# A change to a kernel

A Trainium2 kernel in raw Bass. Each change is traced through the code before it is run; then its result is given, and at the end why.

## The inputs

From the reference program:

~~~python
D_MODEL = 1024
BATCH = 1
SEQ = 512
DEPTH = 2
GRID_W = 64
CTX_LEN = 256
EPS = 1e-6
F32 = jnp.float32
A_HEADS = 4
A_HEAD_DIM = 64
A_WIDTH = A_HEADS * A_HEAD_DIM
A_CHUNK = 128
B_HEADS = 8
B_NOPE = 64
B_ROPE = 32
B_QK = B_NOPE + B_ROPE
B_V = 64
B_WIDTH = B_HEADS * B_V
B_Q_RANK = 256
B_KV_RANK = 128
B_QBLOCK = 128
ROPE_THETA = 10000.0
C_HEADS = 4
C_DK = 64
C_DV = 64
C_KWIDTH = C_HEADS * C_DK
C_WIDTH = C_HEADS * C_DV
C_CHUNK = 64
D_MIX = A_WIDTH + B_WIDTH + C_WIDTH
IN_SPLITS = (A_WIDTH, A_WIDTH, B_Q_RANK, B_KV_RANK, B_ROPE, C_KWIDTH, C_KWIDTH, C_KWIDTH, C_WIDTH, C_WIDTH)
D_IN = sum(IN_SPLITS)
SPLIT_IDX = tuple(sum(IN_SPLITS[:i + 1]) for i in range(len(IN_SPLITS) - 1))
P_HEADS = 8
P_KEY_DIM = 256
P_N_KEYS = 128
P_N_EXPERTS = P_N_KEYS * P_N_KEYS
P_TOPK = 16
P_TOKEN_BLOCK = 128
kernel_name = 'hybrid_dit_gmlp_mla_hgrn2_peer'
_drawn_inputs = setup_inputs
def setup_inputs(seed: int = 0) -> dict:
    key = jax.random.key(seed)
    ks = jax.random.split(key, 26)
    def nrm(k, shape, scale=1.0):
        return jax.random.normal(k, shape, dtype=F32) * scale
    def gain(k, shape):
        return 1.0 + 0.02 * jax.random.normal(k, shape, dtype=F32)
    return {
        'x': nrm(ks[0], (BATCH, SEQ, D_MODEL)),
        'c': nrm(ks[1], (BATCH, D_MODEL)),
        'ctx': nrm(ks[2], (BATCH, CTX_LEN, D_MODEL)),
        'c_ctx': nrm(ks[3], (D_MODEL,)),
        'ln1_w': gain(ks[4], (DEPTH, D_MODEL)),
        'ln2_w': gain(ks[5], (DEPTH, D_MODEL)),
        'w_mod': nrm(ks[6], (DEPTH, D_MODEL, 6 * D_MODEL), 0.5 * D_MODEL ** -0.5),
        'b_mod': nrm(ks[7], (DEPTH, 6 * D_MODEL), 0.02),
        'w_in': nrm(ks[8], (DEPTH, D_MODEL, D_IN), D_MODEL ** -0.5),
        'w_out': nrm(ks[9], (DEPTH, D_MIX, D_MODEL), D_MIX ** -0.5),
        'a_norm_w': gain(ks[10], (DEPTH, A_WIDTH)),
        'a_w_s': nrm(ks[11], (DEPTH, A_HEADS, A_CHUNK, A_CHUNK), A_CHUNK ** -0.5),
        'a_b_s': gain(ks[12], (DEPTH, A_HEADS, A_CHUNK)),
        'b_q_norm_w': gain(ks[13], (DEPTH, B_Q_RANK)),
        'b_w_uq': nrm(ks[14], (DEPTH, B_Q_RANK, B_HEADS * B_QK), B_Q_RANK ** -0.5),
        'b_kv_norm_w': gain(ks[15], (DEPTH, B_KV_RANK)),
        'b_w_ukv': nrm(ks[16], (DEPTH, B_KV_RANK, B_HEADS * (B_NOPE + B_V)), B_KV_RANK ** -0.5),
        'b_q_head_norm_w': gain(ks[17], (DEPTH, B_QK)),
        'b_k_head_norm_w': gain(ks[18], (DEPTH, B_QK)),
        'c_lb_logits': nrm(ks[19], (DEPTH, 2, C_KWIDTH)),
        'c_out_norm_w': gain(ks[20], (DEPTH, C_DV)),
        'p_w_q': nrm(ks[21], (DEPTH, D_MODEL, P_HEADS * P_KEY_DIM), D_MODEL ** -0.5),
        'p_sub_keys': nrm(ks[22], (DEPTH, P_HEADS, 2, P_N_KEYS, P_KEY_DIM // 2), (P_KEY_DIM // 2) ** -0.5),
        'p_u': nrm(ks[23], (DEPTH, P_N_EXPERTS, D_MODEL), D_MODEL ** -0.5),
        'p_v': nrm(ks[24], (DEPTH, P_N_EXPERTS, D_MODEL), 1.0),
    }
def setup_inputs(seed=0):
    import zlib
    import numpy as np
    out = dict(_drawn_inputs(seed))
    spreads = {}
    factors = {'a_norm_w': 2.968,
     'a_b_s': 3.076,
     'b_q_norm_w': 7.634,
     'b_kv_norm_w': 4.848,
     'b_q_head_norm_w': 7.867,
     'b_k_head_norm_w': 6.51,
     'c_out_norm_w': 3.658}
    for name, (base, spread) in spreads.items():
        noise = np.random.default_rng([zlib.crc32(name.encode()), seed]).standard_normal(out[name].shape)
        drawn = base * np.exp(spread * noise) if base else spread * noise
        out[name] = __import__('jax').numpy.asarray(drawn.astype(out[name].dtype))
    for name, factor in factors.items():
        out[name] = (out[name] * factor).astype(out[name].dtype)
    return out
~~~

## The kernel

This version passes the check below. Parts that the changes do not touch are left out, as marked.

~~~python
from collections import defaultdict
from contextlib import ExitStack
import numpy as np
import concourse.bass as bass
from concourse import mybir
P = 128
DEPTH = 2
D = 1024
KD = D // P
NCTX, NLAT = 256, 512
T = NCTX + NLAT
NTT = T // P
# ... lines 13 to 19 left out
AX = mybir.AxisListType
# ... lines 21 to 24 left out
LEVELS = (64, 32, 16, 8, 4, 2, 1)
NLB = 7
TB = 32
NTB = T // TB
MOD_TILES = 6 * KD
# ... lines 30 to 61 left out
class Counts:
# ... lines 63 to 67 left out
    def upto(self, sem, k=1):
        self.n[sem] += k
        return self.at(sem, self.n[sem])
    def bank(self, sem):
        return self.n[sem] % 4
    def enter(self, i, rate):
        self.i, self.rate, self.entry = i, rate, dict(self.n)
    def leave(self, count):
        for sem in list(self.n):
# ... lines 77 to 80 left out
def build_program(nc, mod_pairs, mod_tiles, tiles, x_in, consts, params, bmod, cond, arow, aws, bw, keys, lblog, rope, pu0, pu1, pv0, pv1, gates, out):
    sem_ctx = ExitStack()
    def semaphore(name):
        return sem_ctx.enter_context(nc.semaphore(name))
# ... lines 85 to 104 left out
    psum_V_full = semaphore("psum_V_full")
    psum_V_free = semaphore("psum_V_free")
    psum_A_full = semaphore("psum_A_full")
    psum_A_free = semaphore("psum_A_free")
    inputs_landed = semaphore("inputs_landed")
    act_chain = semaphore("act_chain")
    pool_chain = semaphore("pool_chain")
    dve_chain = semaphore("dve_chain")
# ... lines 113 to 116 left out
    mod_added = semaphore("mod_added")
# ... lines 118 to 140 left out
    lvl_raw = semaphore("lvl_raw")
    lvl_exp = semaphore("lvl_exp")
    qk_ready = semaphore("qk_ready")
    att_ready = semaphore("att_ready")
    att_used = semaphore("att_used")
    unit_passed = semaphore("unit_passed")
    o_raw = semaphore("o_raw")
    osq_ready = semaphore("osq_ready")
    o_root = semaphore("o_root")
    a_done = semaphore("a_done")
    c_done = semaphore("c_done")
    bw_landed = semaphore("bw_landed")
    bsq_ready = semaphore("bsq_ready")
    b_root = semaphore("b_root")
# ... lines 155 to 181 left out
    at = [((nc.sbuf_base + 31) // 32) * 32]
    def place(name, shape, dt=F32, offset=None):
        size = int(np.prod(shape[1:])) * 4
        if offset is None:
            offset = at[0]
            at[0] += (size + 31) // 32 * 32
        return nc.alloc_sbuf_tensor_at(name, shape, dt, offset=offset)
    xT = place("xT", [P, KD, T])
    raw = place("raw", [P, RAW, D])
    SH = at[0]
# ... lines 192 to 199 left out
    modA = place("modA", [P, DEPTH, 2, KD, 2])
    par = place("par", [P, DEPTH, NPAR])
    bm = place("bm", [P, DEPTH * MOD_TILES])
    lb = place("lb", [P, 8, 4])
    c_raw = place("c_raw", [P, KD, 2])
    small = place("small", [P, 160])
    first_key = place("first_key", [P, 4, 2])
    RB = at[0]
    assert RB + 75520 <= nc.sbuf_usable_end, (RB + 75520, nc.sbuf_usable_end)
    def in_r(name, offset, shape, dt=F32):
        assert offset + int(np.prod(shape[1:])) * 4 <= nc.sbuf_usable_end - RB, name
        return place(name, shape, dt, RB + offset)
    o = [0]
    def const(w):
        o[0] += w
# ... lines 215 to 221 stand in the diff
    a_bias = in_r("a_bias", 73472, [P, 2, P])
    a_norm = in_r("a_norm", 74496, [P, 256])
    mod_w = in_r("mod_w", 0, [P, MOD_SLOTS, 2, KD, P])
    sq = in_r("sq", 0, [P, 2, T])
# ... lines 226 to 231 left out
    krx = in_r("krx", 21504, [P, 2, T])
    ci = in_r("ci", 27648, [P, NTT, 256])
    cq = in_r("cq", 33792, [P, 2, T])
    lf = in_r("lf", 39936, [P, 4, T])
# ... lines 236 to 243 stand in the diff
    vn = place("vn", [P, NTT, 256], F32, HL + 6144)
# ... lines 245 to 254 stand in the diff
    bc = in_r("bc", 27648, [P, 4, T])
    vt = in_r("vt", 39936, [P, NTT, BH * BV])
    qn = in_r("qn", 52224, [P, 2, T])
# ... lines 258 to 261 left out
    q_raw = place("q_raw", [P, T], F32, HL)
    q_rot = place("q_rot", [P, T], F32, HL + 3072)
    k_raw = place("k_raw", [P, T], F32, HL + 6144)
    h_rt = place("h_rt", [P, 2, T], F32, HL + 9216)
    b_rt = place("b_rt", [P, 2, T], F32, HL + 9216)
    probs = place("probs", [P, 2, T], F32, HL + 15360)
    ptA = place("ptA", [P, T], F32, HL + 21504)
# ... lines 269 to 301 left out
    psV = nc.alloc_psum_tensor("psV", [P, 4, 512], F32)
    psA = nc.alloc_psum_tensor("psA", [P, 4, 512], F32)
    IN0 = [l * LAYER_TILES for l in range(DEPTH)]
# ... lines 305 to 310 left out
    chunk_f = list(range(NTT))
    chunk_b = [1, 0] + list(range(NTT - 1, 1, -1))
    def recurrence_units(l):
        return [(hp, s, tt, tt == (s + n) // P - 1) for hp in range(2) for s, n, _ in segs_of(l, False)
                for tt in range(s // P, (s + n) // P)]
    def pick(l, u):
        part, j = PASSES[l][u // PICKS]
        return part, j, u % PICKS
    block = sem_ctx.enter_context(nc.Block())
    score_bank = [[] for _ in range(DEPTH)]
    front_bank = []
    @block.tensor
    def _(pe):
        seen = Counts()
        tile_n = [0]
        passed = [0]
        def mm(out_, lhsT, rhs, start, stop, last=False):
            ins = nc.tensor.matmul(out_, lhsT, rhs, start=start, stop=stop)
            if passed[0] and not last:
                ins.then_inc(tile_passed, passed[0])
                passed[0] = 0
            return ins
# ... lines 333 to 365 left out
        def sum_rows(segs, matrix, src, steps=1, rows=P):
            f = seen.bank(psum_A_free)
            pe.wait_ge(psum_A_free, seen.upto(psum_A_free, 2))
            for b, (s, n, _) in enumerate(segs):
                for k in range(steps):
                    ins = mm(psA[0:rows, f + b, 0:n], matrix, src(k)[:, s:s + n], k == 0, k == steps - 1,
                             last=k == steps - 1)
            ins.then_inc(psum_A_full, 2)
        def modulation():
# ... lines 375 to 382 left out
            ins.then_inc(psum_V_full, 4)
        def norm(l, which):
# ... lines 385 to 387 left out
            for k in range(KD):
                pe.wait_ge(sq_ready, seen.upto(sq_ready))
                for b, (s, n, _) in enumerate(segs):
                    ins = mm(psA[:, f + b, 0:n], ones, sq[:, k % 2, s:s + n], k == 0, k == KD - 1,
                             last=b == len(segs) - 1)
# ... lines 393 to 401 left out
        def in_projection(l):
            own, both = segs_of(l, False), segs_of(l, True)
            for t in range(IN_TILES):
                if t < 14:
                    feature_tile("A", both if t in (4, 5) or 8 <= t < 12 else own)
                else:
                    token_tile(own if t < 16 else both)
        def gated_mlp(l):
# ... lines 410 to 412 left out
            for hp in range(2):
# ... lines 414 to 422 left out
                ins.then_inc(psum_V_full, 2)
        def hgrn(l):
            own = segs_of(l, False)
# ... lines 426 to 442 left out
            for i in range(NTT - 1):
                f = seen.bank(psum_V_free)
                pe.wait_ge(psum_V_free, seen.upto(psum_V_free, 2))
                for d in range(2):
                    c = (chunk_f, chunk_b)[d][i]
                    for t in range(2):
                        dt = 2 * d + t
                        ins = mm(psV[:, f, dt * P:(dt + 1) * P], khT[:, c, dt], ci[:, c, t * P:(t + 1) * P],
                                 True, True, last=dt == 3)
                ins.then_inc(psum_V_full, 2)
            pe.wait_ge(qexp_ready, seen.upto(qexp_ready))
# ... lines 454 to 477 stand in the diff
                own_tokens = slice(tt * P, (tt + 1) * P)
                o_ = psA[:, fo, t * P:(t + 1) * P]
                ins = mm(o_, states[:, hp, tt], lf[:, hp, own_tokens], True, False, last=True)
# ... lines 481 to 497 stand in the diff
            pe.sem_inc(unit_passed, 1)
            for u, (_, s, tt, _) in enumerate(units):
                if u + 1 < len(units):
                    scores(u + 1)
                if tt == s // P:
                    fo = seen.bank(psum_A_free)
                    pe.wait_ge(psum_A_free, seen.upto(psum_A_free, 2))
                output(u, fo)
            if l == 0:
                pe.wait_ge(mod_added, 1)
            for hp in range(2):
                pe.wait_ge(osq_ready, seen.upto(osq_ready))
                sum_rows(own, bones, lambda k: o_sq)
        def attention(l):
            own, both = segs_of(l, False), segs_of(l, True)
            pe.wait_ge(c_done, seen.upto(c_done))
            pe.wait_ge(bw_landed, seen.upto(bw_landed, 16))
            pe.wait_ge(bsq_ready, seen.upto(bsq_ready, 2))
            sum_rows(own, ones, lambda k: b_sq[:, k], 2)
            sum_rows(both, ones, lambda k: b_sq[:, 2])
            pe.wait_ge(bn_ready, seen.upto(bn_ready))
            for tt in range(NTT):
                f = seen.bank(psum_A_free)
                pe.wait_ge(psum_A_free, seen.upto(psum_A_free, 1))
                mm(psA[:, f, :], bkv[:, tt * P:(tt + 1) * P], ukv[:, 512:1024], True, True, last=True)\
# ... lines 523 to 564 left out
            def values(h, u, s, n, q, fo):
                pe.wait_ge(pt_ready, seen.upto(pt_ready))
                nt = NTT if s else NCTX // P
                end = (q + 1) * P == n
# ... lines 569 to 571 left out
                if end:
                    ins.then_inc(psum_V_full, 1)
            units = [(s, n, q) for s, n, _ in own for q in range(n // P)]
# ... lines 575 to 584 left out
            def attend(h):
                fo = {}
# ... lines 587 to 603 left out
                if l == 0:
                    modulate(h, [per_head - 1])
                    pe.wait_ge(mod_passed, MOD_FRONT + (h + 1) * per_head)
                    pe.sem_inc(psum_V_full, 1)
# ... lines 608 to 615 left out
                feature_tile("V", segs_of(l, False))
        def route(l):
            segs = segs_of(l, False)
            pe.wait_ge(keys_landed, seen.upto(keys_landed, 16))
            def score(t):
# ... lines 621 to 627 left out
                ins.then_inc(psum_V_full, 2)
            for t in range(WQ_TILES):
                feature_tile("A", segs)
# ... lines 631 to 633 left out
            for tt in GATHERED[l]:
                f = seen.bank(psum_A_free)
                pe.wait_ge(psum_A_free, seen.upto(psum_A_free, 2))
                for k in range(KD):
                    o_ = psA[:, f + k // 4, (k % 4) * P:(k % 4 + 1) * P]
# ... lines 639 to 661 left out
            if l == 0:
                modulate(MOD_NEXT - mod_done[0])
                pe.wait_ge(mod_passed, MOD_LATER)
                pe.sem_inc(psum_V_full, 2)
        def build_gates(l):
            tb0, tb1 = gate_blocks(l)
            assert not passed[0]
            with pe.Fori(0, (tb1 - tb0) // 2) as i:
                seen.enter(i, {oh_ready: 2 * GROUPS, oh_first: 2 * GROUPS, psum_A_free: 2 * GROUPS})
                for g in range(2 * GROUPS):
# ... lines 672 to 675 left out
                    for j in range(4):
                        ins = mm(psA[:, f, j * P:(j + 1) * P], onehot[:, g % 4, 1, j], onehot[:, g % 4, 0, j], True, True,
                                 last=True)
# ... lines 679 to 757 left out
    def _(sp):
        seen = Counts()
# ... lines 760 to 814 left out
    def _(pool):
        seen = Counts()
# ... lines 817 to 827 left out
        for l in range(DEPTH):
# ... lines 829 to 842 left out
            def first_one_hots(i, last):
                for g in range(2 * GROUPS):
                    pool.wait_ge(oh_passed, seen.at(oh_passed, base + g - 2 + (2 * GROUPS * steps if last else 0)))
                    pool.wait_ge(pool_chain, seen.upto(pool_chain))
                    if not last:
                        t = i * (2 * TB) + (tb0 * TB + 4 * (g + 1) + 2)
                        nc.gpsimd.tensor_copy(first_key[:, (g + 1) % 4], idxT[:, 0, bass.ds(t, 2)]).then_inc(pool_chain, 1)
# ... lines 850 to 885 left out
        pool.wait_ge(x_ready, seen.upto(x_ready, 1 + 2 * DEPTH))
# ... lines 887 to 889 left out
    def _(act):
        seen = Counts()
        seen.n[psum_A_free] = 4
        A = nc.scalar.activation
        splits = [0]
        def split_to(end):
            while splits[0] < end:
# ... lines 897 to 901 left out
                A(split_hi[:, n % SPLIT].rearrange("p k n -> p (k n)"), raw[:, n % RAW, :], ACT.Copy).then_inc(hi_done, 1)
# ... lines 903 to 905 left out
        def norm(l, which):
# ... lines 907 to 919 left out
            A(root[:, t0:T], root[:, t0:T], ACT.Exp, scale=-0.5).then_inc(root_ready, 1)
# ... lines 921 to 933 left out
        def in_projection(l):
            own = segs_of(l, False)
            both = segs_of(l, True)
            for t in range(IN_TILES):
# ... lines 938 to 956 left out
                else:
                    dst = (av, ci)[(t - 14) // 2]
                    c0 = (t % 2) * P
# ... lines 960 to 965 left out
            act.sem_inc(proj_ready, 1)
        def gated_mlp(l):
# ... lines 968 to 971 left out
            A(small[:, 24:48], small[:, 0:24], ACT.Ln, bias=EPS_COL, scale=1.0 / 64).then_inc(act_chain, 1)
            act.wait_ge(act_chain, seen.upto(act_chain))
            A(small[:, 24:48], small[:, 24:48], ACT.Exp, scale=-0.5).then_inc(a_root, 1)
            act.wait_ge(a_root, seen.upto(a_root))
        def hgrn(l):
            own = segs_of(l, False)
# ... lines 978 to 981 left out
            A(lf[:], lf[:], ACT.Exp, scale=-1.0).then_inc(e_exp, 1)
            act.wait_ge(e_exp, seen.upto(e_exp))
            for tt in range(NTT):
                f = seen.bank(psum_A_full)
                act.wait_ge(psum_A_full, seen.upto(psum_A_full, 2))
                A(khT[:, tt].rearrange("p d n -> p (d n)"), psA[:, f, :], ACT.Copy).then_inc(psum_A_free, 2)
                act.wait_ge(psum_A_free, seen.upto(psum_A_free, 2))
            act.sem_inc(khT_ready, 1)
# ... lines 990 to 1000 stand in the diff
            for u, (hp, s, tt, end) in enumerate(units):
                if u + 1 < len(units):
                    decays(u + 1)
                if end:
                    f = seen.bank(psum_A_full)
                    act.wait_ge(psum_A_full, seen.upto(psum_A_full, 2))
                    n = (tt + 1) * P - s
                    A(mixF[:, 6 + hp, s:s + n], psA[:, f, 0:n], ACT.Copy).then_inc(psum_A_free, 2)
                    act.wait_ge(psum_A_free, seen.upto(psum_A_free, 2))
            t0 = own[-1][0]
            for hp in range(2):
                if hp:
                    act.wait_ge(o_raw, seen.upto(o_raw))
                A(o_sq[:, t0:T], mixF[:, 6 + hp, t0:T], ACT.Square).then_inc(osq_ready, 1)
                act.wait_ge(osq_ready, seen.upto(osq_ready))
                f = seen.bank(psum_A_full)
                act.wait_ge(psum_A_full, seen.upto(psum_A_full, 2))
                for b, (s, n, _) in enumerate(own):
                    ins = A(o_rt[:, s:s + n], psA[:, f + b, 0:n], ACT.Ln, bias=EPS_COL, scale=1.0 / 64)
                ins.then_inc(psum_A_free, 2)
                act.wait_ge(psum_A_free, seen.upto(psum_A_free, 2))
                A(o_rt[:, t0:T], o_rt[:, t0:T], ACT.Exp, scale=-0.5).then_inc(o_root, 1)
                act.wait_ge(o_root, seen.upto(o_root))
        def attention(l):
            own, both = segs_of(l, False), segs_of(l, True)
            t0 = own[-1][0]
# ... lines 1027 to 1039 left out
            A(b_rt[:, 1], b_rt[:, 1], ACT.Exp, scale=-0.5).then_inc(b_root, 1)
            act.wait_ge(b_root, seen.upto(b_root))
            for tt in range(NTT):
                f = seen.bank(psum_A_full)
                act.wait_ge(psum_A_full, seen.upto(psum_A_full, 1))
                A(vt[:, tt, :], psA[:, f, :], ACT.Copy).then_inc(psum_A_free, 1)
                act.wait_ge(psum_A_free, seen.upto(psum_A_free, 1))
            act.sem_inc(v_ready, 1)
# ... lines 1048 to 1051 left out
            def project(h, part):
                if part == 0 and h:
                    act.wait_ge(head_ready, seen.upto(head_ready))
                for s, n, _ in own[0:1] if part == 0 else own[1:] if part == 1 else ():
# ... lines 1056 to 1059 left out
                    A(q_rot[64:96, s:s + n], psA[64:96, f + 1, 0:n], ACT.Copy).then_inc(psum_A_free, 2)
                    act.wait_ge(psum_A_free, seen.upto(psum_A_free, 2))
                if part == 1:
# ... lines 1063 to 1069 left out
                    act.sem_inc(headsq, 1)
                if part == 2:
# ... lines 1072 to 1084 left out
                    A(h_rt[0:BQK, 1], h_rt[0:BQK, 1], ACT.Exp, scale=-0.5).then_inc(head_root, 1)
                    act.wait_ge(head_root, seen.upto(head_root))
            units = [(s, n, q) for s, n, _ in own for q in range(n // P)]
            def evacuate(u, nkeys):
                f = seen.bank(psum_A_full)
                act.wait_ge(psum_A_full, seen.upto(psum_A_full, 2))
                A(pts[u % 2][:, 0:nkeys], pair(f)[:, 0:nkeys], ACT.Copy).then_inc(psum_A_free, 2)
                act.wait_ge(psum_A_free, seen.upto(psum_A_free, 2))
                act.sem_inc(pt_ready, 1)
            u = [0]
            def exponent(i):
# ... lines 1096 to 1104 left out
                A(dst, src, ACT.Exp, bias=small[:, 48 + b:49 + b], accum_out=small[:, 50 + b:51 + b]).then_inc(psum_A_free, 2)
                act.wait_ge(psum_A_free, seen.upto(psum_A_free, 2))
                act.sem_inc(exp_done, 1)
# ... lines 1108 to 1130 left out
        def route(l):
            segs = segs_of(l, False)
            for t in range(WQ_TILES):
# ... lines 1134 to 1136 left out
                copy_pair(f, segs, ACT.Copy, q_hp[:, t % 2]).then_inc(psum_A_free, 2)
                act.wait_ge(psum_A_free, seen.upto(psum_A_free, 2))
                act.sem_inc(q_ready, 1)
            for j in range(len(GATHERED[l])):
                f = seen.bank(psum_A_full)
                act.wait_ge(psum_A_full, seen.upto(psum_A_full, 2))
                A(h_tok[:, :, j * P:(j + 1) * P], psA[:, f:f + 2, :].rearrange("p b (k t) -> p (b k) t", t=P),
                  ACT.Copy).then_inc(psum_A_free, 2)
                act.wait_ge(psum_A_free, seen.upto(psum_A_free, 2))
            act.sem_inc(htok_ready, 1)
            for tt in route_order(l):
                act.wait_ge(cand_raw, seen.upto(cand_raw))
                A(best[:], best[:], ACT.Exp).then_inc(cand_exp, 1)
# ... lines 1150 to 1154 left out
                A(idxT[:, :, tt * P:(tt + 1) * P],
                                psA[:, f, 0:384].rearrange("p (j t) -> p j t", j=3), ACT.Copy).then_inc(psum_A_free, 1)
                act.wait_ge(psum_A_free, seen.upto(psum_A_free, 1))
                act.sem_inc(sel_copied, 1)
# ... lines 1159 to 1162 left out
        def build_gates(l):
            tb0, tb1 = gate_blocks(l)
            with act.Fori(0, (tb1 - tb0) // 2) as i:
                seen.enter(i, {psum_A_full: 2 * GROUPS, psum_A_free: 2 * GROUPS, g_stored[0]: 16, g_stored[1]: 16})
                for b in range(2):
# ... lines 1168 to 1175 left out
                    act.sem_inc(gates_full, 1)
            seen.leave((tb1 - tb0) // 2)
        def experts(l):
# ... lines 1179 to 1184 left out
            def high(c, s):
                act.wait_ge(product_ready, seen.upto(product_ready))
                A(W_hi[:, s % 2, c, 0:n], gel[:, c, 0:n], ACT.Copy).then_inc(whi_ready, 1)
# ... lines 1188 to 1211 left out
        for b in range(2):
            act.sem_inc(g_stored[b], 16)
# ... lines 1214 to 1219 left out
        A(lb[:, 3:5, :], lb[:, 3:5, :], ACT.Exp).then_inc(lb_exp, 1)
# ... lines 1221 to 1239 left out
    def _(dve):
        seen = Counts()
        seen.n[psum_V_free] = 4
        V = nc.vector
        splits = [0]
        def split_one():
# ... lines 1246 to 1251 left out
            V.tensor_tensor(split_lo[:, n % SPLIT].rearrange("p k n -> p (k n)"), raw[:, n % RAW, :],
                            split_hi[:, n % SPLIT].rearrange("p k n -> p (k n)").bitcast(F32), ALU.subtract).then_inc(lo_done, 1)
# ... lines 1254 to 1278 left out
        def gated_mlp(l):
            t0 = 0 if l < DEPTH - 1 else NCTX // P
            dve.wait_ge(av_squared, seen.upto(av_squared))
            V.tensor_reduce(small[:, 4 * t0:24], av_sq[:, t0:].rearrange("p t (h c) -> p (t h) c", c=64), AX.X, ALU.add).then_inc(a_sums, 1)
# ... lines 1283 to 1285 left out
            V.tensor_tensor(v4, av[:, t0:].rearrange("p t (h c) -> p (t h) c", c=64),
                                     small[:, 24 + 4 * t0:48].unsqueeze(2).broadcast_to([P, 24 - 4 * t0, 64]), ALU.mult).then_inc(dve_chain, 1)
            dve.wait_ge(dve_chain, seen.upto(dve_chain))
            dve.wait_ge(aw_landed, seen.upto(aw_landed, 48))
            V.tensor_tensor(vn[:, t0:], vn[:, t0:], a_norm[:].unsqueeze(1).broadcast_to([P, NTT - t0, 256]), ALU.mult).then_inc(vn_ready, 1)
            dve.wait_ge(vn_ready, seen.upto(vn_ready))
            segs = segs_of(l, False)
            for hp in range(2):
                f = seen.bank(psum_V_full)
                dve.wait_ge(psum_V_full, seen.upto(psum_V_full, 2))
# ... lines 1296 to 1302 left out
            V.tensor_tensor(mixF[:, 0:2, t0:T], mixF[:, 0:2, t0:T], au[:, :, t0:T], ALU.mult).then_inc(dve_chain, 1)
            dve.wait_ge(dve_chain, seen.upto(dve_chain))
            dve.sem_inc(a_done, 1)
        def hgrn(l):
            own = segs_of(l, False)
# ... lines 1308 to 1316 left out
            for dt in range(4):
                if dt < 2:
                    ins = V.tensor_tensor_scan(cb[:, dt], resets[:, 0:T], lf[:, dt], 0.0, ALU.mult, ALU.add)
                else:
                    ins = V.tensor_tensor_scan(cb[:, dt, ::-1], resets[:, 1:T + 1][:, ::-1], lf[:, dt, ::-1], 0.0,
                                               ALU.mult, ALU.add)
            ins.then_inc(dve_chain, 1)
            dve.wait_ge(dve_chain, seen.upto(dve_chain))
            for dt in range(4):
                b4 = cb[:, dt].rearrange("p (c t) -> p c t", t=P)
                end = b4[:, :, P - 1:P] if dt < 2 else b4[:, :, 0:1]
                ins = V.tensor_tensor(lf[:, dt].rearrange("p (c t) -> p c t", t=P), b4,
                                      end.broadcast_to([P, NTT, P]), ALU.subtract)
            ins.then_inc(e_raw, 1)
            dve.wait_ge(e_raw, seen.upto(e_raw))
# ... lines 1332 to 1337 stand in the diff
                col = P - 1 if d == 0 else 0
                ins = V.tensor_copy(small[:, 52 + 12 * d:64 + 12 * d].rearrange("p (a c) -> p a c", a=2),
                                    lf[:, 2 * d:2 * d + 2, col::P])
            ins.then_inc(dve_chain, 1)
            dve.wait_ge(dve_chain, seen.upto(dve_chain))
            t0 = own[-1][0]
            for d in range(2):
                ins = V.tensor_tensor(lf[:, 2 * d:2 * d + 2, t0:T], lf[:, 2 * d:2 * d + 2, t0:T], cq[:, :, t0:T], ALU.mult)
# ... lines 1346 to 1348 left out
            for i in range(NTT - 1):
                f = seen.bank(psum_V_full)
                dve.wait_ge(psum_V_full, seen.upto(psum_V_full, 2))
                for d in range(2):
                    order = chunk_f if d == 0 else chunk_b
                    c, nxt = order[i], order[i + 1]
                    for t in range(2):
                        dt = 2 * d + t
                        for r in (slice(0, 64), slice(64, 128)):
                            ins = V.scalar_tensor_tensor(
                                states[r, dt, nxt, r], states[r, dt, c, r], small[r, 52 + 6 * dt + c:53 + 6 * dt + c],
                                psV[r, f, dt * P + r.start:dt * P + r.stop], ALU.mult, ALU.add)
                ins.then_inc(psum_V_free, 2)
                dve.wait_ge(psum_V_free, seen.upto(psum_V_free, 2))
            dve.sem_inc(state_ready, 1)
# ... lines 1364 to 1409 stand in the diff
                dve.wait_ge(mod_passed, MOD_FRONT)
                n = slice(MOD_FIRST, MOD_FIRST + MOD_FRONT)
                V.tensor_tensor(mod[:, n, :], psA[:, front_bank[0], 0:2 * MOD_FRONT].rearrange("p (n j) -> p n j", j=2),
                                bm[:, n].unsqueeze(2).broadcast_to([P, MOD_FRONT, 2]), ALU.add).then_inc(mod_added, 1)
                dve.wait_ge(mod_added, 1)
            decayed(0)
            for u in range(1, len(units)):
                if u + 1 < len(units):
                    log_decays(u + 1)
                decayed(u)
                scores(u - 1)
            scores(len(units) - 1)
            dve.wait_ge(att_used, seen.upto(att_used, 2))
            dve.wait_ge(unit_passed, seen.upto(unit_passed, 3))
            for hp in range(2):
                dve.wait_ge(o_root, seen.upto(o_root))
                V.scalar_tensor_tensor(mixF[:, 6 + hp, t0:T], mixF[:, 6 + hp, t0:T],
                                                par[:, l, PAR["conorm"]:PAR["conorm"] + 1], o_rt[:, t0:T], ALU.mult, ALU.mult).then_inc(dve_chain, 1)
                dve.wait_ge(dve_chain, seen.upto(dve_chain))
                V.tensor_tensor(mixF[:, 6 + hp, t0:T], mixF[:, 6 + hp, t0:T], cg[:, hp, t0:T], ALU.mult).then_inc(dve_chain, 1)
                dve.wait_ge(dve_chain, seen.upto(dve_chain))
                if hp == 0:
                    dve.sem_inc(o_raw, 1)
            dve.sem_inc(c_done, 1)
        def attention(l):
            own, both = segs_of(l, False), segs_of(l, True)
            t0 = own[-1][0]
            def pcol(name, rows=slice(0, P), i=0):
                return par[rows, l, PAR[name] + i:PAR[name] + i + 1]
            R = slice(64, 96)
# ... lines 1440 to 1453 left out
            V.tensor_tensor(krx[R, 0], krx[R, 0], krx[R, 1], ALU.add).then_inc(dve_chain, 1)
            dve.wait_ge(dve_chain, seen.upto(dve_chain))
            N = slice(0, 64)
            def project(h, part):
# ... lines 1458 to 1464 left out
                else:
# ... lines 1466 to 1468 left out
                    V.tensor_tensor(q_raw[R, t0:T], q_raw[R, t0:T], q_rot[R, t0:T], ALU.add).then_inc(dve_chain, 1)
# ... lines 1470 to 1472 left out
                    dve.sem_inc(head_ready, 1)
            units = [(s, n, q) for s, n, _ in own for q in range(n // P)]
            u = [0]
            def row_max(i):
# ... lines 1477 to 1479 left out
                V.tensor_reduce(small[:, 48 + b:49 + b], src, AX.X if s else AX.XY, ALU.max, negate=True).then_inc(negmax_ready, 1)
# ... lines 1481 to 1488 left out
            def attend(h):
# ... lines 1490 to 1499 left out
                for s, n, _ in own:
                    f = seen.bank(psum_V_full)
                    dve.wait_ge(psum_V_full, seen.upto(psum_V_full, 1))
                    r = slice(64 * (h % 2), 64 * (h % 2) + 64)
                    V.tensor_copy(mixF[r, 2 + h // 2, s:s + n], psV[r, f, 0:n]).then_inc(psum_V_free, 1)
# ... lines 1505 to 1507 left out
            for h in range(BH):
                attend(h)
                if l == 0:
                    f = seen.bank(psum_V_full)
                    dve.wait_ge(psum_V_full, seen.upto(psum_V_full, 1))
                    k = MOD_OWN // BH
                    n = slice(MOD_FIRST + MOD_FRONT + h * k, MOD_FIRST + MOD_FRONT + (h + 1) * k)
                    V.tensor_tensor(mod[:, n, :], psV[:, f, 0:2 * k].rearrange("p (n j) -> p n j", j=2),
                                    bm[:, n].unsqueeze(2).broadcast_to([P, k, 2]), ALU.add).then_inc(psum_V_free, 1)
# ... lines 1517 to 1520 left out
        def mix_split(l):
            t0 = segs_of(l, False)[-1][0]
            for k in range(KD):
                V.tensor_copy(mix_r[:, k % 2, t0:T], mixF[:, k, t0:T]).then_inc(dve_chain, 1)
                dve.wait_ge(dve_chain, seen.upto(dve_chain))
                V.tensor_tensor(h_lo[:, k, t0:T], mixF[:, k, t0:T], mix_r[:, k % 2, t0:T].bitcast(F32), ALU.subtract).then_inc(mix_lo, 1)
# ... lines 1527 to 1533 left out
        def x_signal():
            dve.sem_inc(x_ready, 1)
        def route(l):
            segs = segs_of(l, False)
            tts = [(b, tt, tt - s // P) for b, (s, n, _) in enumerate(segs) for tt in range(s // P, (s + n) // P)]
            for t in range(WQ_TILES):
                split_to(min(WQ0[l] + t + 3, EX0[l] if l == 0 else EX0[l] + 2))
                f = seen.bank(psum_V_full)
                dve.wait_ge(psum_V_full, seen.upto(psum_V_full, 2))
# ... lines 1543 to 1667 left out
        def experts(l):
# ... lines 1669 to 1677 left out
            def low(c, s):
                dve.wait_ge(whi_ready, seen.upto(whi_ready))
                V.tensor_tensor(W_lo[:, s % 2, c, 0:n], gel[:, c, 0:n], W_hi[:, s % 2, c, 0:n].bitcast(F32),
                                ALU.subtract).then_inc(w_ready, 1)
# ... lines 1682 to 1744 left out
            dve.sem_inc(y_ready, 1)
# ... lines 1746 to 1763 left out
        dve.wait_ge(psum_V_full, seen.upto(psum_V_full, 4))
        V.tensor_tensor(mod[:, 0:MOD_FIRST, :], psV[:, f, 0:2 * MOD_FIRST].rearrange("p (n j) -> p n j", j=2),
                        bm[:, 0:MOD_FIRST].unsqueeze(2).broadcast_to([P, MOD_FIRST, 2]), ALU.add).then_inc(psum_V_free, 4)
        dve.wait_ge(psum_V_free, seen.upto(psum_V_free, 4))
        def norm_scales(l, w):
            name = ("ln1", "ln2")[w]
            scale = mod[:, l * MOD_TILES + w * 24 + 8:l * MOD_TILES + w * 24 + 16, :]
            V.scalar_tensor_tensor(modA[:, l, w], scale, 1.0,
                                   par[:, l, PAR[name]:PAR[name] + 8].unsqueeze(2).broadcast_to([P, KD, 2]),
                                   ALU.add, ALU.mult).then_inc(dve_chain, 1)
# ... lines 1774 to 1777 left out
        V.tensor_tensor(lb[:, 4, :], lb[:, 1, :], lb[:, 2, :], ALU.subtract).then_inc(dve_chain, 1)
        dve.wait_ge(dve_chain, seen.upto(dve_chain))
        dve.sem_inc(mod_ready, 1)
        dve.wait_ge(lb_exp, seen.upto(lb_exp))
        V.tensor_tensor(lb[:, 2, :], lb[:, 3, :], lb[:, 4, :], ALU.add).then_inc(dve_chain, 1)
# ... lines 1783 to 1789 left out
        for l in range(DEPTH):
# ... lines 1791 to 1800 left out
            for t in range(OUT_TILES):
                split_to(OUT0[l] + t + 3)
                f = seen.bank(psum_V_full)
                dve.wait_ge(psum_V_full, seen.upto(psum_V_full, 2))
# ... lines 1805 to 1812 left out
def shape_constants():
    p = np.arange(P)
    ident = np.eye(P)
    ones = np.ones((P, P))
    bones = (p[:, None] // 64 == p[None, :] // 64).astype(float)
# ... lines 1818 to 1830 stand in the diff
    inv = (f32(10000.0) ** (-np.arange(BR // 4, dtype=f32) / f32(BR // 4))).astype(f32)
    r = np.arange(BR)
    where = np.where(r[:, None] // 16 == 0, n[None, :] // 64, n[None, :] % 64).astype(f32)
    ang = (where * inv[r % 8][:, None]).astype(f32)
    sign = np.where(r % 16 < 8, -1.0, 1.0)[:, None]
    rope = np.zeros((BR, 2, 2, T))
# ... lines 1837 to 1839 left out
    parts = [ident, ones, bones, iota, iota16, masks.reshape(P, -1), resets]
    return np.ascontiguousarray(np.concatenate(parts, axis=1).astype(f32)), rope.reshape(BR, 4, T).astype(f32)
# ... lines 1842 to 1851 left out
    A = np.asarray
# ... lines 1853 to 1862 left out
    tiles = np.empty((N_TILES, P, D), np.float32)
    at = 0
# ... lines 1865 to 1921 left out
~~~

## The check

Each version is built for the chip and then run in the instruction-level simulator with its race detector on. The run must end, and the outputs must be finite and agree with the reference within bounds. A version can fail by a data race, a semaphore race, a deadlock, NaN or inf, wrong values, a read of memory that it has not written, or a refusal by the build. The simulator fills memory that was never written with NaN and refuses most reads of bytes that still belong to an earlier tile.

## Change 1, to the kernel above

~~~diff
--- before.py
+++ after.py
@@ -215,7 +215,7 @@
         return cst[:, o[0] - w:o[0]]
     ident, ones, bones, iota = const(P), const(P), const(P), const(P)
     iota16 = const(TOPK)
-    masks = const(2 * NLB * 64).rearrange("p (d l t) -> p d l t", d=2, l=NLB)
+    masks = const(NLB * 64).rearrange("p (l t) -> p l t", l=NLB)
     resets = const(T + 1)
     assert o[0] == CW
     a_wsT = in_r("a_wsT", 71424, [P, 4, P])
@@ -236,8 +236,8 @@
     kk = in_r("kk", 52224, [P, 4, T])
     cg = in_r("cg", 64512, [P, 2, T])
     attm = in_r("attm", 70656, [P, 2, NLB, 64])
-    attF = in_r("attF", 74240, [P, 2, P])
-    attR = in_r("attR", 75264, [P, 64])
+    att = in_r("att", 0, [P, 2, 2, 2, 64])
+    kk_sum = in_r("kk_sum", 6144, [P, 2, T])
     mixF = place("mixF", [P, KD, T], F32, HB)
     HL = HB + KD * T * 4
     av_sq = place("av_sq", [P, NTT, 256], F32, HL)
@@ -245,10 +245,10 @@
     cb = place("cb", [P, 4, T], F32, HB + 6144)
     states = place("states", [P, 4, NTT, P], F32, HL)
     khT = place("khT", [P, NTT, 4, P], F32, HL + 12288)
-    lvl_qs = (place("lvl_q0", [P, 7, 2, P], F32, HL + 12288), place("lvl_q1", [P, 7, 2, P], F32, SH),
-              place("lvl_q2", [P, 7, 2, P], F32, SH + 8192))
-    lvl_ks = (in_r("lvl_k0", 0, [P, 7, 2, P]), place("lvl_k1", [P, 7, 2, P], F32, SH + 16384),
-              place("lvl_k2", [P, 7, 2, P], F32, SH + 16384 + 8192))
+    lvls = (place("lvl0", [P, 2, NLB, P], F32, HL + 12288), place("lvl1", [P, 2, NLB, P], F32, SH),
+            place("lvl2", [P, 2, NLB, P], F32, SH + 8192))
+    def halves(ap, offset, m, step):
+        return bass.AP(ap.tensor, ap.offset + offset, [list(ap.ap[0]), [2 * m, P // (2 * m)], [step, 2], [1, m]])
     o_sq = in_r("o_sq", 0, [P, T])
     o_rt = in_r("o_rt", 3072, [P, T])
     w_uq = in_r("w_uq", 0, [P, 2048 + 1024])
@@ -454,24 +454,22 @@
             pe.wait_ge(state_ready, seen.upto(state_ready))
             def scores(u):
                 hp, _, tt, _ = units[u]
-                lvl_q, lvl_k = lvl_qs[u % 3], lvl_ks[u % 3]
+                lvl = lvls[u % 3]
                 pe.wait_ge(qk_ready, seen.upto(qk_ready))
+                f = seen.bank(psum_V_free)
+                pe.wait_ge(psum_V_free, seen.upto(psum_V_free, 2))
                 for hd in range(2):
                     r = slice(64 * hd, 64 * hd + 64)
-                    f = seen.bank(psum_V_free)
-                    pe.wait_ge(psum_V_free, seen.upto(psum_V_free, 2))
-                    for d in range(2):
-                        for half in range(2):
-                            hs = slice(64 * half, 64 * half + 64)
-                            cs = slice(tt * P + 64 * half, tt * P + 64 * half + 64)
-                            for li in range(1, NLB):
-                                mm(psV[hs, f + d, (li - 1) * 64:li * 64], lvl_k[r, li, d, hs],
-                                   lvl_q[r, li, d, hs], True, True)
-                            mm(psV[hs, f + d, 384:448], kk[r, 2 * d + hp, cs], cq[r, hp, cs], True, True)
-                        a, b = (slice(0, 64), slice(64, 128)) if d == 0 else (slice(64, 128), slice(0, 64))
-                        ins = mm(psV[a, f + d, 448:512], lvl_k[r, 0, d, a], lvl_q[r, 0, d, b], True, True,
-                                 last=d == 1)
-                    ins.then_inc(psum_V_full, 2)
+                    for half in range(2):
+                        hs = slice(64 * half, 64 * half + 64)
+                        other = slice(64 - 64 * half, 128 - 64 * half)
+                        cs = slice(tt * P + 64 * half, tt * P + 64 * half + 64)
+                        for li in range(1, NLB):
+                            mm(psV[hs, f + hd, (li - 1) * 64:li * 64], lvl[r, 0, li, hs], lvl[r, 1, li, hs], True, True)
+                        mm(psV[hs, f + hd, 384:448], kk_sum[r, hp, cs], cq[r, hp, cs], True, True)
+                        ins = mm(psV[hs, f + hd, 448:512], lvl[r, 0, 0, hs], lvl[r, 1, 0, other], True, True,
+                                 last=hd == 1 and half == 1)
+                ins.then_inc(psum_V_full, 2)
             def output(u, fo):
                 hp, s, tt, end = units[u]
                 t = tt - s // P
@@ -481,17 +479,22 @@
                 if u + 1 < len(units):
                     ins.then_inc(unit_passed, 1)
                 mm(o_, states[:, 2 + hp, tt], lf[:, 2 + hp, own_tokens], False, False)
+                pe.wait_ge(att_ready, seen.upto(att_ready))
                 for hd in range(2):
-                    pe.wait_ge(att_ready, seen.upto(att_ready))
                     h = 2 * hp + hd
-                    ins = mm(psA[64 * hd:64 * hd + 64, fo, t * P:(t + 1) * P], ci[:, tt, h * 64:(h + 1) * 64],
-                             attF[:, hd], False, True, last=True)
-                    if hd == 1 and end:
-                        ins.then_inc(psum_A_full, 2)
-                        pe.wait_ge(psum_A_full, seen.n[psum_A_free])
-                        pe.sem_inc(att_used, 1)
-                    else:
-                        ins.then_inc(att_used, 1)
+                    for half in range(2):
+                        hs = slice(64 * half, 64 * half + 64)
+                        other = slice(64 - 64 * half, 128 - 64 * half)
+                        o_ = psA[64 * hd:64 * hd + 64, fo, t * P + 64 * half:t * P + 64 * half + 64]
+                        mm(o_, ci[hs, tt, h * 64:(h + 1) * 64], att[hs, u % 2, 0, hd], False, False)
+                        ins = mm(o_, ci[other, tt, h * 64:(h + 1) * 64], att[other, u % 2, 1, hd], False, True,
+                                 last=hd == 1 and half == 1)
+                if end:
+                    ins.then_inc(psum_A_full, 2)
+                    pe.wait_ge(psum_A_full, seen.n[psum_A_free])
+                    pe.sem_inc(att_used, 1)
+                else:
+                    ins.then_inc(att_used, 1)
             units = recurrence_units(l)
             scores(0)
             pe.wait_ge(psum_V_full, seen.n[psum_V_free])
@@ -990,11 +993,10 @@
             A(lf[:], cb[:], ACT.Exp).then_inc(gx_exp, 1)
             act.wait_ge(gx_exp, seen.upto(gx_exp))
             def decays(u):
-                lvl_q = lvl_qs[u % 3]
+                lvl = lvls[u % 3]
                 act.wait_ge(lvl_raw, seen.upto(lvl_raw))
-                A(lvl_q[:], lvl_q[:], ACT.Abs).then_inc(act_chain, 1)
-                act.wait_ge(act_chain, seen.upto(act_chain))
-                A(lvl_q[:], lvl_q[:], ACT.Exp, scale=-1.0).then_inc(lvl_exp, 1)
+                A(lvl[:, 0], lvl[:, 0], ACT.Exp, scale=-1.0)
+                A(lvl[:, 1], lvl[:, 1], ACT.Exp).then_inc(lvl_exp, 1)
                 act.wait_ge(lvl_exp, seen.upto(lvl_exp))
             units = recurrence_units(l)
             decays(0)
@@ -1332,6 +1334,8 @@
             dve.wait_ge(e_exp, seen.upto(e_exp))
             V.tensor_tensor(lf[:], lf[:], kk[:], ALU.mult).then_inc(khat_ready, 1)
             dve.wait_ge(khat_ready, seen.upto(khat_ready))
+            V.tensor_tensor(kk_sum[:], kk[:, 0:2], kk[:, 2:4], ALU.add).then_inc(dve_chain, 1)
+            dve.wait_ge(dve_chain, seen.upto(dve_chain))
             dve.wait_ge(khT_ready, seen.upto(khT_ready))
             dve.wait_ge(gx_exp, seen.upto(gx_exp))
             for d in range(2):
@@ -1364,46 +1368,43 @@
             units = recurrence_units(l)
             def log_decays(u):
                 hp, _, tt, _ = units[u]
-                lvl_q = lvl_qs[u % 3]
+                lvl = lvls[u % 3]
                 if u >= 3:
                     dve.wait_ge(unit_passed, seen.upto(unit_passed))
                 for li, m in enumerate(LEVELS):
                     for d in range(2):
-                        b3 = cb[:, 2 * d + hp, tt * P:(tt + 1) * P].rearrange("p (b t) -> p b t", t=2 * m)
+                        b = cb[:, 2 * d + hp, tt * P:(tt + 1) * P]
+                        b3 = b.rearrange("p (b t) -> p b t", t=2 * m)
                         ref = b3[:, :, m - 1:m] if d == 0 else b3[:, :, m:m + 1]
-                        ins = V.tensor_tensor(lvl_q[:, li, d].rearrange("p (b t) -> p b t", t=2 * m), b3,
-                                              ref.broadcast_to([P, P // (2 * m), 2 * m]), ALU.subtract)
+                        to_k_then_q = halves(lvl[:, 0, li], 0, m, NLB * P + m)
+                        to_q_then_k = halves(lvl[:, 1, li], 0, m, m - NLB * P)
+                        ins = V.tensor_tensor(to_k_then_q if d == 0 else to_q_then_k, halves(b, 0, m, m),
+                                              ref.unsqueeze(2).broadcast_to([P, P // (2 * m), 2, m]), ALU.subtract)
                 ins.then_inc(lvl_raw, 1)
                 dve.wait_ge(lvl_raw, seen.upto(lvl_raw))
             def decayed(u):
                 hp, _, tt, _ = units[u]
-                lvl_q, lvl_k = lvl_qs[u % 3], lvl_ks[u % 3]
+                lvl = lvls[u % 3]
                 c0 = tt * P
                 dve.wait_ge(lvl_exp, seen.upto(lvl_exp))
-                V.tensor_tensor(lvl_k[:], lvl_q[:],
-                                kk[:, hp:4:2, c0:c0 + P].unsqueeze(1).broadcast_to([P, 7, 2, P]), ALU.mult)
-                flat = lvl_q[:].rearrange("p l d t -> p (l d) t")
-                V.tensor_tensor(flat, flat, cq[:, hp, c0:c0 + P].unsqueeze(1).broadcast_to([P, 14, P]),
+                for li, m in enumerate(LEVELS):
+                    k3 = halves(lvl[:, 0, li], 0, m, m)
+                    V.tensor_tensor(k3, k3, halves(kk[:, hp, c0:c0 + P], 0, m, 2 * T + m), ALU.mult)
+                V.tensor_tensor(lvl[:, 1], lvl[:, 1], cq[:, hp, c0:c0 + P].unsqueeze(1).broadcast_to([P, NLB, P]),
                                 ALU.mult).then_inc(qk_ready, 1)
                 dve.wait_ge(qk_ready, seen.upto(qk_ready))
             def scores(u):
-                for hd in range(2):
-                    f = seen.bank(psum_V_full)
-                    dve.wait_ge(psum_V_full, seen.upto(psum_V_full, 2))
-                    if u:
-                        dve.wait_ge(att_used, seen.upto(att_used))
-                    V.tensor_tensor(attm[:], psV[:, f:f + 2, 0:448].rearrange("p d (l t) -> p d l t", l=NLB),
-                                    masks, ALU.mult).then_inc(dve_chain, 1)
-                    dve.wait_ge(dve_chain, seen.upto(dve_chain))
-                    V.tensor_reduce(attR[:], attm[:].rearrange("p d l t -> p t (d l)"), AX.X, ALU.add).then_inc(dve_chain, 1)
-                    dve.wait_ge(dve_chain, seen.upto(dve_chain))
-                    F = attF[:, hd]
-                    V.tensor_copy(F[0:64, 0:64], attR[0:64, :])
-                    V.tensor_copy(F[64:128, 64:128], attR[64:128, :])
-                    V.tensor_copy(F[0:64, 64:128], psV[0:64, f, 448:512])
-                    V.tensor_copy(F[64:128, 0:64], psV[64:128, f + 1, 448:512]).then_inc(psum_V_free, 2)
-                    dve.wait_ge(psum_V_free, seen.upto(psum_V_free, 2))
-                    dve.sem_inc(att_ready, 1)
+                f = seen.bank(psum_V_full)
+                dve.wait_ge(psum_V_full, seen.upto(psum_V_full, 2))
+                V.tensor_tensor(attm[:], psV[:, f:f + 2, 0:448].rearrange("p h (l t) -> p h l t", l=NLB),
+                                masks.unsqueeze(1).broadcast_to([P, 2, NLB, 64]), ALU.mult).then_inc(dve_chain, 1)
+                dve.wait_ge(dve_chain, seen.upto(dve_chain))
+                if u >= 2:
+                    dve.wait_ge(att_used, seen.upto(att_used))
+                V.tensor_copy(att[:, u % 2, 1], psV[:, f:f + 2, 448:512]).then_inc(psum_V_free, 2)
+                V.tensor_reduce(att[:, u % 2, 0], attm[:].rearrange("p h l t -> p h t l"), AX.X, ALU.add).then_inc(att_ready, 1)
+                dve.wait_ge(psum_V_free, seen.upto(psum_V_free, 2))
+                dve.wait_ge(att_ready, seen.upto(att_ready))
             log_decays(0)
             log_decays(1)
             if l == 0:
@@ -1818,13 +1819,11 @@
     iota = np.broadcast_to(p[None, :], (P, P))
     iota16 = np.broadcast_to(np.arange(TOPK)[None, :], (P, TOPK))
     s, t = np.arange(64)[:, None], np.arange(64)[None, :]
-    masks = np.zeros((P, 2, NLB, 64))
+    masks = np.zeros((P, NLB, 64))
     for li, m in enumerate(LEVELS[1:]):
         same = s // (2 * m) == t // (2 * m)
-        left, right = s // m % 2 == 0, t // m % 2 == 1
-        masks[:, 0, li] = np.tile(same & left & right, (2, 1))
-        masks[:, 1, li] = np.tile(same & ~left & ~right, (2, 1))
-    masks[:, :, NLB - 1] = np.tile(s == t, (2, 1))[:, None, :]
+        masks[:, li] = np.tile(same & (s // m % 2 != t // m % 2), (2, 1))
+    masks[:, NLB - 1] = np.tile(s == t, (2, 1))
     resets = np.broadcast_to((np.arange(T + 1) % P != 0)[None, :], (P, T + 1))
     f32 = np.float32
     n = np.arange(NLAT)
~~~

### Trace

1. The hunks, in order.
 - `masks` shrinks to [P, 7, 64], 448 columns fewer.
 - `attF`/`attR` go. `att` is placed at R+0 and `kk_sum` at R+6144.
 - Six level buffers become three `lvls`, and `halves` builds access patterns by hand.
 - PE `scores` takes 2 psV banks per unit instead of 4, with bank f+hd.
 - PE `output` makes four K=64 pairs, with one `att_ready` wait and one `att_used` increment per unit.
 - ACT `decays` becomes two Exps with no Abs.
 - DVE adds `kk_sum`, rewrites `log_decays` and `decayed`, and runs `scores` once per unit.
 - The host masks are merged over direction.

2. Constants. `const(NLB * 64)` lowers `o[0]` by 448, and `assert o[0] == CW` must hold. The host array shrinks by the same 448 through `masks.reshape(P, -1)`. The definition of `CW` is left out, so whether it follows is not shown. No verdict rests on it.

3. Space.
 - `att` is 2·2·2·64·4 = 2048 B, at R 0..2048.
 - `kk_sum` is 6144 B, at R 6144..12288, past the end of `att`.
 - `attm` ends at 70656+3584 = 74240.
 - Each `lvl` is 2·7·128·4 = 7168 B. `lvl1` at SH ends before SH+8192.
 - `lvl0` covers the same bytes as the old `lvl_q0`, on top of `khT`. PE's `khT` reads precede `state_ready`, as the psV waits of the state loop show.

4. Does `kk_sum` destroy something live? Lines 226 to 231 are left out. The old `lvl_k0` covered 0..7168 during the recurrence, so whatever starts at 6144 was already dead there. If `au` lies there, its last reader is the `mixF ... au` product, followed by `dve.wait_ge(dve_chain, ...)` before `hgrn`. The later `w_uq` (0..12288) is read only in attention. The exact neighbours stay unseen, and nothing printed contradicts the placement.

5. Does `att` clash with `o_sq` (0..3072)? ACT writes `o_sq` after its wait on `psum_A_full` for the last end unit. PE raises that semaphore on the last matmul that reads `att`, which orders the two.

6. `log_decays` by hand, m=64, d=0. The pattern is [128,1],[7·128+64,2],[1,64] from `lvl[:,0,0]`. The first half lands in k at 0..63, the second in q at 64..127. For d=1, from `lvl[:,1,0]` with step 64−896, the first half lands in q at 0..63 and the second in k at 64..127. Together they write every k and q element once. At m=1 there are 64 blocks of 2 and the same split. All addresses stay inside the 1792-element row. `ref.unsqueeze(2)` is [P, n, 1, 1], broadcast to [P, n, 2, m]. Three free dims match what the removed `broadcast_to([P, 7, 2, P])` multiply already used.

7. Signs without Abs: can Exp overflow? With d=0 and left keys, b−ref ≥ 0, because cb falls along the chunk, and `scale=-1.0` gives ≤ 1. Right queries have b−ref ≤ 0, and plain Exp gives ≤ 1. With d=1 the scan is reversed: right keys have b−ref ≥ 0 and left queries ≤ 0. All factors are bounded, so masked entries are finite times zero.

8. `decayed`: `halves(kk[:, hp, ...], 0, m, 2 * T + m)` takes `kk[hp]` on left halves and `kk[hp+2]` on right halves, which is the index 2·d+hp for d=0 and d=1. Queries multiply `cq` for both. Output and first input are identical patterns, so there is no shifted overlap.

9. Scores algebra. Within one half, the mask `s // m % 2 != t // m % 2` in the same block admits left key/right query (d=0) and right key/left query (d=1). The diagonal uses `kk_sum·cq`, the sum of both directions. Columns 448..511 hold key half `hs` against the other query half. In `output`, query half `half` takes `att[hs,...,0]` plus `att[other,...,1]`, whose rows are keys in `other` and columns are queries in `half`. That agrees.

10. Banks. Two per unit: f = 2, 0, 2, 0. Layer 0 has 12 units (24) and layer 1 has 8 (16), both multiples of 4, so later bank numbers do not shift. All 512 columns on all 128 partitions of both banks are now written before DVE reads them.

11. Counts.
 - `att_used`: n increments. DVE waits for u ≥ 2, n−2 times, plus `upto(att_used, 2)`, total n. `scores(2)` waits for 1, which is `output(0)`, the last reader of `att[0]`.
 - `unit_passed`: 1 + (n−1) increments; waits n−3 plus 3. `log_decays(3)` waits for 1, raised after `scores(0)` finished. `log_decays(5)` waits for 3, raised by the first matmul of `output(1)`, after `scores(2)`.
 - `att_ready`, `qk_ready`, `lvl_raw`, `lvl_exp`: one per unit on both sides.

12. Deadlock? PE `scores(1)` needs `decayed(1)`, which precedes DVE `scores(0)`; `output(0)` then gets `att_ready` 1. PE `scores(2)` needs the bank freed by DVE `scores(0)`. ACT at end unit v has already done `decays(v+1)`, which is all DVE needs to reach `scores(v)`. At the last unit, DVE runs `scores(len(units) - 1)` after the loop. No cycle.

13. DVE order. The psV product is waited by `dve_chain` before the copy raises `psum_V_free`. The reduce alone raises `att_ready`, while PE also reads the half written by the copy. The Trainium skill (PSUM page) gives VectorE a strict FIFO queue, and the copy stands before the reduce. `attm` is rewritten only after `dve.wait_ge(att_ready, ...)`. The two ACT Exps touch separate halves, the second carrying the increment.

14. PSUM bits in `output`. The states matmul with start=True covers 128 columns and all partitions, setting their bits. Later ones pass start=False and, going by these bits alone, add. Earlier `t` columns lose bits but keep data and are complete.

15. Row tiles. `mm(o_, ci[hs...])` and `mm(o_, ci[other...])` use array rows 0–63 and 64–127, and both write the same bank and quadrants back to back. The Trainium skill (PSUM page) says writes from different row tiles into one bank × quadrant can collide on the chip. The removed version used K=128 here. Both matmuls sit on one in-order PE queue, so the values accumulate in order. Whether the race detector treats this pair as a bank conflict is not shown. This remains an open hazard. In PE `scores` the bank is f+hd and the row tile is also chosen by hd, so none arises there.

16. Weighing. Arithmetic, coverage, counts and lifetimes close on printed lines. Two things do not: the row-tile pair of step 15, possible as a data race, and the unseen `CW`. The riskiest new access is the double-buffered `att`, closed by `if u >= 2: dve.wait_ge(att_used, ...)`. The forecast is a pass, with the row-tile conflict as the main doubt.

Verdict before the run: it passes the check (chance of passing: 73 in 100).

### Result

The version failed with a data race.

~~~text
PsumBankConflict: PSUM bank conflict (core 0): PE WRITE(psA) and the earlier PE WRITE(psA) both use PSUM bank 6, partitions 0-31, and nothing orders them: the earlier instruction is PE instruction #1591 and engine PE is only synchronized with PE instructions through #1556. PSUM collision: two Tensor Engine matmuls from different row tiles (stationary operands at SBUF partitions 0 and 64, tiling mode 64x64) write the same PSUM bank quadrant (partitions 0-63 and 0-63) without ordering. The PE array runs different row tiles of one tiling mode concurrently; on trn2 this is NRT error 1004 (PSUM_COLLISION) at 4 or more fp32 columns per matmul and silently wrong sums at 1-2 columns.
Prior Instruction I-1851 :  PE Matmult wait:S[att_ready]>=1 out=[dt.float32@psA_set+1024:[[2048, 64], [1, 64]]] in=[dt.float32@att_82_set:[[512, 64], [1, 64]], dt.float32@ci_76_set+512:[[1536, 64], [1, 64]]] start_tensor_calc=False stop_tensor_calc=False tile_size=(64, 64) tile_position=(0, 0) 
Current Instruction I-1852 :  PE Matmult out=[dt.float32@psA_set+1024:[[2048, 64], [1, 64]]] in=[dt.float32@att_82_set+32896:[[512, 64], [1, 64]], dt.float32@ci_76_set+98816:[[1536, 64], [1, 64]]] start_tensor_calc=False stop_tensor_calc=True tile_size=(64, 64) tile_position=(64, 0) 
~~~

## Trying a fix

Step 15 already found this fault. I-1851 (`ci[hs]`, SBUF partition 0) and I-1852 (`ci[other]`, partition 64) write one `psA` region at `half` 0. Restoring K=128 needs `att` stored by query column. One semaphore inside each unit would leave successive units' row tiles unordered.

~~~diff
--- before.py
+++ after.py
@@ -237,5 +237,5 @@
     cg = in_r("cg", 64512, [P, 2, T])
     attm = in_r("attm", 70656, [P, 2, NLB, 64])
-    att = in_r("att", 0, [P, 2, 2, 2, 64])
+    att = in_r("att", 0, [P, 2, 2, P])
     kk_sum = in_r("kk_sum", 6144, [P, 2, T])
     mixF = place("mixF", [P, KD, T], F32, HB)
@@ -483,11 +483,6 @@
                 for hd in range(2):
                     h = 2 * hp + hd
-                    for half in range(2):
-                        hs = slice(64 * half, 64 * half + 64)
-                        other = slice(64 - 64 * half, 128 - 64 * half)
-                        o_ = psA[64 * hd:64 * hd + 64, fo, t * P + 64 * half:t * P + 64 * half + 64]
-                        mm(o_, ci[hs, tt, h * 64:(h + 1) * 64], att[hs, u % 2, 0, hd], False, False)
-                        ins = mm(o_, ci[other, tt, h * 64:(h + 1) * 64], att[other, u % 2, 1, hd], False, True,
-                                 last=hd == 1 and half == 1)
+                    ins = mm(psA[64 * hd:64 * hd + 64, fo, t * P:(t + 1) * P], ci[:, tt, h * 64:(h + 1) * 64],
+                             att[:, u % 2, hd], False, True, last=hd == 1)
                 if end:
                     ins.then_inc(psum_A_full, 2)
@@ -1402,6 +1397,13 @@
                 if u >= 2:
                     dve.wait_ge(att_used, seen.upto(att_used))
-                V.tensor_copy(att[:, u % 2, 1], psV[:, f:f + 2, 448:512]).then_inc(psum_V_free, 2)
-                V.tensor_reduce(att[:, u % 2, 0], attm[:].rearrange("p h l t -> p h t l"), AX.X, ALU.add).then_inc(att_ready, 1)
+                for half in range(2):
+                    hs = slice(64 * half, 64 * half + 64)
+                    other = slice(64 - 64 * half, 128 - 64 * half)
+                    ins = V.tensor_copy(att[hs, u % 2, :, other], psV[hs, f:f + 2, 448:512])
+                ins.then_inc(psum_V_free, 2)
+                for half in range(2):
+                    hs = slice(64 * half, 64 * half + 64)
+                    ins = V.tensor_reduce(att[hs, u % 2, :, hs], attm[hs].rearrange("p h l t -> p h t l"), AX.X, ALU.add)
+                ins.then_inc(att_ready, 1)
                 dve.wait_ge(psum_V_free, seen.upto(psum_V_free, 2))
                 dve.wait_ge(att_ready, seen.upto(att_ready))
~~~

Each head now has one K=128 matmul over all key rows, so no second row tile writes its `psA` quadrants. The four DVE writes fill all 128 query columns on all 128 partitions, and `att` still takes 2048 bytes. Each semaphore keeps its count; the last copy and the last reduce carry the increments. The sliced access patterns are a small risk. A fault in a later unit, hidden by the stop in the first output, is the larger one. Chance of passing: 87 in 100.

The patched version passed the check.

The run confirms that a full-height matmul per head clears the conflict, and no second fault appeared; the patched version was not run on a chip. It cures the fault. It gives up the K=64 products of `output` and the single copy and single reduce of DVE `scores`, and keeps the rest. No run tested the try's claim that a semaphore inside each unit would fall short.

## Why change 1 failed

The deciding rule is in the message and in the Trainium skill's PSUM page: row tiles of one tiling mode run concurrently and may not write one bank × quadrant together. Before the change, `ci[:, tt, ...]` with `attF[:, hd]` read all 128 key rows, so each product was a single full-height row tile.

A chip would be harmed: the page measured error 1004 at 4 or more fp32 columns, and here there are 64. This kernel on a chip: not run.

The trace in hindsight. Step 15 found the exact pair and the rule, then left it open: "Whether the race detector treats this pair as a bank conflict is not shown." It assumed that "Both matmuls sit on one in-order PE queue, so the values accumulate in order." The warning that it cites denies this for different row tiles. `hs` and `other` start at 0 and 64, `o_` is the same for both, and no wait separates them, so nothing orders the two writes on any schedule. Step 16 called the race merely "possible" and forecast a pass.

Step 13 leans on a strict FIFO to say that the `att` copy has landed when the reduce raises `att_ready`. The patched version still raises `att_ready` from a reduce behind the copies, and the simulator accepted it.

To carry over. When two matmuls use different row tiles of one tiling mode, as the K=64 pieces of a split full-height matmul can, compare the PSUM banks and the 32-partition quadrants that they write, whatever the columns. They need different banks, different quadrants, or a wait or an explicit drain between them, because PE queue order does not separate their writes.
